# A change to a kernel

A Trainium2 kernel in raw Bass. Each change is traced through the code before it is run; then its result is given, and at the end why.

## The inputs

From the reference program:

~~~python
D_MODEL = 1024
BATCH = 1
SEQ = 256
DEPTH = 2
MIX_WIDTH = D_MODEL
SSD_HEADS = 8
SSD_HEAD_DIM = 64
SSD_INNER = SSD_HEADS * SSD_HEAD_DIM
SSD_GROUPS = 2
SSD_STATE = 128
SSD_CONV = 4
SSD_CHUNK = 256
SSD_XBC = SSD_INNER + 2 * SSD_GROUPS * SSD_STATE
SC_HEADS = 4
SC_HEAD_DIM = 64
SC_WIDTH = SC_HEADS * SC_HEAD_DIM
SC_CONV = 3
NSA_HEADS = 4
NSA_HEAD_DIM = 64
NSA_WIDTH = NSA_HEADS * NSA_HEAD_DIM
NSA_KV = NSA_HEAD_DIM
CMP_BLOCK = 32
CMP_STRIDE = 16
CMP_HIDDEN = 128
SEL_BLOCK = 64
SEL_TOPK = 16
SEL_LOCAL = 2
WINDOW = 512
Q_BLOCK = 128
ROPE_THETA = 10000.0
D_FF = 2752
FFN_CONV = 3
EPS = 1e-6
NEG = -1e30
FORCE = 1e9
IN_SIZES = (SSD_INNER, SSD_XBC, SSD_HEADS, SC_WIDTH, SC_WIDTH, SC_WIDTH, NSA_WIDTH,
            NSA_KV, NSA_KV, NSA_KV, NSA_KV, NSA_KV, NSA_KV, 3 * NSA_HEADS)
N_IN = sum(IN_SIZES)
GRID_W = 64
CTX_LEN = 256
N_MIXERS = 4
N_MOD = 9
D_FF_2 = 2816
ROPE_BASE = 10000.0
ROPE_DIM = 64
NEG_INF = -1e30
MLA_HEADS = 8
MLA_Q_RANK = 512
MLA_NOPE = 128
def setup_inputs(seed=0):
    out = dict(first_inputs(seed))
    for name, value in second_inputs(seed + 1).items():
        if name != "x":
            out[name + "_2"] = value
    return out
def setup_inputs(seed=0):
    import zlib
    import numpy as np
    out = dict(_drawn_inputs(seed))
    spreads = {}
    factors = {'ssd_d': 5.875,
     'ssd_norm_w': 3.509,
     'cmp_k_pos': 8.0,
     'cmp_v_pos': 8.0,
     'ffn_norm_w': 3.17,
     'ffn_conv_b': 3.16,
     'final_norm_w': 2.776,
     'mod_b_2': 2.872,
     'norm_g_2': 8.0,
     'final_norm_g_2': 2.802,
     'mla_q_norm_2': 8.0,
     'mla_kv_norm_2': 8.0,
     'swa_sink_2': 8.0}
    for name, (base, spread) in spreads.items():
        noise = np.random.default_rng([zlib.crc32(name.encode()), seed]).standard_normal(out[name].shape)
        drawn = base * np.exp(spread * noise) if base else spread * noise
        out[name] = jnp.asarray(drawn.astype(out[name].dtype))
    for name, factor in factors.items():
        out[name] = (out[name] * factor).astype(out[name].dtype)
    return out
~~~

## The kernel

This version passes the check below. Parts that the changes do not touch are left out, as marked.

~~~python
from contextlib import ExitStack
import concourse.bass as bass
import numpy as np
from concourse import mybir
F32 = mybir.dt.float32
F32R = mybir.dt.float32r
ALU = mybir.AluOpType
ACT = mybir.ActivationFunctionType
AXX = mybir.AxisListType.X
P = 128
DM = 1024
KD = DM // P
T = 256
EPS = 1e-6
NEG = -1e30
LAYERS = 2
# ... lines 17 to 20 left out
FF1, FF1_TILES = 2752, 22
FF1_UP = [f"l{_l}_up" for _l in range(LAYERS)]
CMP_BLOCK, CMP_STRIDE, N_CMP = 32, 16, 15
# ... lines 24 to 30 left out
RAW = 4
HALVES = 2
PANEL = 2048
HALF_FF = 11
DOWN = HALF_FF * P
RAW_W = T + 2
# ... lines 37 to 50 left out
IN_ORDER = (0, 1, 3, 7, 8, 9, 10, 11, 12, 5, 6, 4)
# ... lines 52 to 60 left out
SPLIT_AT = {}
# ... lines 62 to 67 left out
        SPLIT_AT[_at] = len(SPLIT_AT)
# ... lines 69 to 96 left out
ORDER, RAW_AT = [], {}
# ... lines 98 to 102 left out
    RAW_AT[_name, _n] = _k
# ... lines 104 to 109 left out
    out, at = {}, 0
# ... lines 111 to 126 left out
        self.at = {}
    def take(self, name, n):
        base = self.at.get(name, 0)
        self.at[name] = base + n
        return base
class Chain:
    def __init__(self, eng, sem):
        self.eng, self.sem, self.n = eng, sem, 0
    def __call__(self, ins):
        self.n += 1
        ins.then_inc(self.sem, 1)
        self.eng.wait_ge(self.sem, self.n)
def raw_slot(name, n):
    return RAW_AT[name, n] % RAW
def landed_value(name, n):
    return RAW_AT[name, n] // RAW * 16 + 16
# ... lines 143 to 145 left out
def ff1_pair(name, n):
    return name in FF1_UP and n == FF1_TILES - 1
def landed_part(name, n, x):
    first, blocks = half_used(name, n)
    if blocks:
        return x[:, 0:PANEL].rearrange("p (t k c) -> p t k c", t=2, k=KD)[:, :, :, 0:64]
    return x[:, 0:KD * P if first else panel_width(name, n)]
def split_part(name, n, x):
    first, blocks = half_used(name, n)
    at = KD * P if (name, n) == raws_of(name, 1)[-1] and name.endswith("_in") else 0
# ... lines 156 to 161 stand in the diff
def k_half(x, i):
    return x[:, 0:PANEL].rearrange("p (t k c) -> p t k c", t=2, k=KD)[:, :, i * (KD // 2):(i + 1) * (KD // 2), :]
def pair_tile_of(name, m):
    return name == "m1b_down" and m < KD - 1
def half_slot(name, n):
    return SPLIT_AT[name, n] % HALVES
def two_blocks(nc, xT, ctxT, params_d, consts_d, weights, out_d):
    ctx = ExitStack()
    with ctx:
        bytes_at = [nc.sbuf_base + 31 & ~31]
        def sb(name, shape, dt=F32, at=None):
            off = bytes_at[0] if at is None else at
            size = 4 * int(np.prod(shape[1:])) + 31 & ~31
            if at is None:
                bytes_at[0] += size
            assert off + size <= nc.sbuf_usable_end, name
            return nc.alloc_sbuf_tensor_at("sb_" + name, shape, dt, offset=off)
        sems = {}
        def S(name):
            if name not in sems:
                sems[name] = ctx.enter_context(nc.semaphore(name))
            return sems[name]
        raw = [sb(f"raw{s}", [P, PANEL]) for s in range(RAW)]
        w_hi = [sb(f"w_hi{s}", [P, PANEL], F32R) for s in range(HALVES)]
        w_lo = [sb(f"w_lo{s}", [P, PANEL], F32R) for s in range(HALVES)]
        res = sb("res", [P, KD, 2 * T])
        H = bytes_at[0]
# ... lines 189 to 194 stand in the diff
        turns = sb("turns", [P, 2, T], at=H + 20480)
        tpos = sb("tpos", [P, CMP_BLOCK * N_CMP + 20], at=H + 23552)
        tpos_of = tpos[:, 0:CMP_BLOCK * N_CMP].rearrange("p (c i n) -> p c i n", c=2, i=CMP_BLOCK // 2)
        kvr = sb("kvr", [P, T], at=H + 25600)
        kvv = sb("kvv", [P, T], at=H + 28672)
        sct = sb("sct", [P, 2, T], at=H + 26624)
# ... lines 201 to 218 left out
        rstd = sb("rstd", [P, 2 * T])
        rstd_of, rstd_squared = rstd[:, T:2 * T], sq_sum[:, T:2 * T]
        inv = {n: sb(f"inv{n}", [P, P]) for n in (1024, 512, 256)}
        A = bytes_at[0]
# ... lines 223 to 228 left out
        decays = [sb(f"decays{i}", [P, 2, 384], at=H + at) for i, at in enumerate((16384, 29696))]
# ... lines 230 to 233 left out
        prod = sb("prod", [P, 2 * T], at=A + 4096)
        ucv = sb("ucv", [P, 2, 2, 2 + T], at=A + 6144)
        products = sb("products", [P, DM], at=A + 6144)
# ... lines 237 to 243 stand in the diff
        hid_parts = sb("hid_parts", [P, P])
        pick = sb("pick", [P, 2, N_CMP])
        stat = sb("stat", [P, 2, 32])
# ... lines 247 to 253 left out
        bank = [ctx.enter_context(nc.psum_tensor(f"bank{b}", [P, 512], F32)) for b in range(8)]
# ... lines 255 to 265 left out
        U, at = region(0, U_TILES, UW)
        xc, at = region(at, 8, T)
        xdt, at = region(at, 2, INNER)
        yss = U[:, 0:4, PAD:UW]
        nsa_y = U[:, 4:6, PAD:UW]
        krq, at = region(at, 4, T)
        tm, at = region(at, 2, TM)
        acsT, at = region(at, T)
        nPCT, at = region(at, 2, P)
        lat_hi = sb("lat_hi", [P, 6, 512], F32R, at=M)
        lat_lo = [sb(f"lat_lo{i}", [P, 3, 512], F32R, at=H + 16384 * i + 10240) for i in range(2)]
        key_rope, at = region(6 * 512, 512)
# ... lines 278 to 288 left out
        sq_q, at = region(KD * 2 * T, 8, T)
        sq_qrot, at = region(at, 8, T)
        sq_k, at = region(at, SWA_KV, 512)
        sq_v, at = region(at, 4, T)
# ... lines 293 to 297 left out
            return pair_bank(p, 6) if p else bank[5]
        def lat_unit(u):
            p, b = u // 4, u % 4
# ... lines 301 to 310 stand in the diff
            q = (l * N_MOD + c) * KD + k
            return modT[:, q, s:s + 1]
        def ctx_scaled(k):
# ... lines 314 to 340 left out
        def _(sp):
            for q in (0, 2, 3):
                sp.dma_start(res[:, 2 * q:2 * q + 2, 0:T], xT[:, 2 * q:2 * q + 2, :]).then_inc(S(f"x_in{q}"), 16)
            sp.sem_inc(S("raw_free"), RAW)
            for k, (name, n, width) in enumerate(ORDER):
# ... lines 346 to 351 left out
                sp.wait_ge(S("raw_free"), k + 1)
                slot = raw_slot(name, n)
# ... lines 354 to 357 left out
                if begin:
                    sp.dma_start(raw[slot][:, 0:begin], src[:, 0:begin]).then_inc(S("front_landed"), 16)
                sp.dma_start(raw[slot][:, begin:width], src[:, begin:width]).then_inc(S(f"landed{slot}"), 16)
# ... lines 361 to 365 left out
        def _(pool):
# ... lines 367 to 375 left out
                    nc.gpsimd.tensor_tensor(cc, cc, U[:, U_SCH + t, PAD:UW], ALU.mult).then_inc(S("short_prod"), 1)
            def mixed_lows(l):
                for k, src, highs in ((6, nsa_y[:, 0, :], 1), (4, sct[:, 0, :], 3)):
# ... lines 379 to 393 stand in the diff
                    mixed_lows(i // 3)
        @block.tensor
        def _(pe):
# ... lines 397 to 400 left out
            def mm3(out, w, x, start, stop):
                (wh, wl), (xh, xl) = w, x
                mm(out, wh, xh, start, False)
                mm(out, wh, xl, False, False)
                return mm(out, wl, xh, False, stop)
            def mm_beside(out, w, pair, start, stop):
                wh, wl = w
                mm(out, wh, pair, start, False)
# ... lines 409 to 416 stand in the diff
                if k < KD // 2:
                    pe.wait_ge(S("entry_low"), ENTERED[name, n])
                else:
                    return panel(name, n)
                slot = half_slot(name, n)
                return w_hi[slot], w_lo[slot]
            def whole(name, n):
                slot = raw_slot(name, n)
                pe.wait_ge(S(f"landed{slot}"), landed_value(name, n))
                return raw[slot]
            def both(pair, *index):
                return tuple(x[index] for x in pair)
            def cols(w, a, n=P):
                return both(w, slice(None), slice(a, a + n))
# ... lines 431 to 533 left out
            def project_by_stream(name, ready):
# ... lines 535 to 537 left out
                for n in range(KD // 2):
                    w = panel(name, n)
                    for s, at in ((0, slice(0, T)), (1, slice(T, 2 * T))) if n == KD // 2 - 1 else ((0, slice(0, 2 * T)),):
                        for t in range(2):
# ... lines 542 to 556 left out
                            else:
                                last.then_inc(S("panels_used" if s and t else "part_done"), 1)
                return sums
            def down_by_stream(name, mid_base):
# ... lines 561 to 566 left out
                for m in range(KD):
# ... lines 568 to 574 left out
                    last.then_inc(S("panels_used" if m < KD - 2 else "part_done"), 1)
                for m in (KD - 2, KD - 1):
# ... lines 577 to 582 left out
                    last.then_inc(S("panels_used"), 1)
                return sums
            def project(name, N, ready):
                b = take("res_done", KD)
                h = h_of(N)
                for n in range(KD // 2):
                    w = panel(name, n)
                    for t in range(2):
# ... lines 591 to 598 left out
                        last.then_inc(S("panels_used" if t else "half_panel"), 1)
            def down(name, N, mid_base):
# ... lines 601 to 604 left out
                for n in range(KD * per):
# ... lines 606 to 609 left out
                    for k in range(HALF_FF):
# ... lines 611 to 615 left out
                        else:
                            last = mm3(bank[4 + m % 2][:, 0:N], cols(w, k * P), both(f, slice(None), at), *edges)
                    last.then_inc(S("panels_used"), 1)
            def up(name, count, N, sem, ready=None, first=0):
                b = take(sem, count)
                h = h_of(N)
                for n in range(first, count):
# ... lines 623 to 625 left out
                    for half in range(2):
                        o = bank[2 * (n % 2) + half][:, 0:N]
                        for k in range(KD):
                            if ready and n == half == 0:
                                ready(k)
                            last = mm3(o, cols(w, (half * KD + k) * P), both(h, slice(None), k), k == 0, k == KD - 1)
                    last.then_inc(S("panels_used"), 1)
                return b
            def ffn1_raw(l):
# ... lines 635 to 643 stand in the diff
                        pe.wait_ge(S("up_evac"), b + n - 1)
                    if n == 0:
# ... lines 646 to 658 stand in the diff
                b = take("ff_mid", FF2_TILES)
                def step(n, w, half, k):
                    return mm3(bank[2 * (n % 2) + half][:, 0:RAW_W], cols(w, (half * KD + k) * P),
                               [x[:, :] for x in raw_of(k, True)],
                               k == 0, k == KD - 1)
                for n in range(FF2_TILES):
                    w = panel(name + "_up", n)
                    if n >= 2:
                        pe.wait_ge(S("ff_mid"), b + n - 1)
                    if n == 0:
                        pe.wait_ge(S("shift_split"), 1)
                        for half in range(2):
                            for k in range(KD - 1):
                                ready(k)
                                step(n, w, half, k)
# ... lines 674 to 679 left out
                    last.then_inc(S("panels_used"), 1)
# ... lines 681 to 687 left out
            def mixers(l):
                L = f"l{l}"
# ... lines 690 to 694 left out
                if l:
                    pe.wait_ge(S("high"), SPLIT_AT[L + "_in", 0] + 1)
                for k in range(KD):
                    if l == 0 and k < KD - 2:
                        pe.wait_ge(S("front_high"), k // 2 + 1)
                    elif l == 0:
                        pe.wait_ge(S("high"), 1)
# ... lines 702 to 714 left out
                last.then_inc(S("panels_used"), 1)
                slot = half_slot(L + "_in", IN_ORDER[1])
                pe.wait_ge(S("high"), SPLIT_AT[L + "_in", IN_ORDER[1]] + 1)
# ... lines 718 to 732 left out
                last.then_inc(S("panels_used"), 1)
# ... lines 734 to 1053 left out
            def lat_flips(u):
                W = lat_unit(u)[3]
# ... lines 1056 to 1216 left out
        def _(act):
            take = Tally().take
            def run(out, in_, func, **kw):
                return nc.scalar.activation(out, in_, func, **kw)
            def panel_done(name, n):
                act.wait_ge(S("panels_used"), SPLIT_AT[name, n] + 1)
            def high(name, n):
# ... lines 1224 to 1230 left out
            def entry_high(name, n, i):
                slot = raw_slot(name, n)
# ... lines 1233 to 1287 left out
            def res_square(N, layers=False):
# ... lines 1289 to 1292 left out
                def tile(k):
# ... lines 1294 to 1296 left out
                    if layers:
                        run(h_thin[0][:, k, :], res[:, k, 0:T], ACT.Identity,
                            scale=par("attn_norm1", k, k + 1)).then_inc(S("norm_high"), 1)
# ... lines 1300 to 1367 left out
            def first_input():
                slot, s = raw_slot("l0_in", 0), half_slot("l0_in", 0)
                for i in range(4):
                    if i == 0:
                        act.wait_ge(S("front_landed"), 16)
                    if i == 2:
                        first_squared((KD - 2, KD - 1))
                        act.wait_ge(S(f"landed{slot}"), landed_value("l0_in", 0))
                    at = slice(*FRONT[i])
                    run(w_hi[s][:, at], raw[slot][:, at], ACT.Copy).then_inc(S("front_high" if i < 3 else "high"), 1)
# ... lines 1378 to 1385 left out
            def project_raw(name, after, gain, shifted=False):
# ... lines 1387 to 1389 left out
                def tile(k):
                    act.wait_ge(S("res_done"), b + k + 1)
                    run(raw_of(k, shifted)[0][:, 0:T], res[:, k, 0:T], ACT.Identity, scale=gain(k)).then_inc(S("norm_high"), 1)
# ... lines 1393 to 1398 left out
                high(after, 1)
# ... lines 1400 to 1408 left out
            def ffn1(l, after):
                name = f"l{l}"
                u = take("up_evac", FF1_TILES)
                p = take("product_ready", FF1_TILES)
                g = take("gate_ready", FF1_TILES)
                fh = hidden(f_hi, T)
# ... lines 1415 to 1420 stand in the diff
                    if k > 2:
                        act.wait_ge(S("sq_added"), ctx_adds + k - 2)
                    out = sq_sum if k == 0 else sq[:, k % 2, :]
# ... lines 1424 to 1427 left out
                def mid_high(n):
                    act.wait_ge(S("product_ready"), p + n + 1)
                    run(fh[:, n, :], prod[:, n % 2 * T:(n % 2 + 1) * T], ACT.Copy).then_inc(S("mid_high"), 1)
                def tile(n, ahead):
# ... lines 1432 to 1435 left out
                    act.wait_ge(S("up_evac"), u + n + 1)
                    pair = ff1_pair(name + "_up", n)
                    if pair:
                        act.wait_ge(S("pair_taps"), l + 1)
                    for half in range(1 if pair else 2):
# ... lines 1441 to 1446 stand in the diff
                        ctx_square(n - 12)
                sweep(name + "_up", FF1_TILES, tile, name + "_down")
                high(name + "_down", 2)
                gated(FF1_TILES - 1)
                mid_high(FF1_TILES - 1)
# ... lines 1452 to 1455 left out
            def down_to_streams(name, after):
# ... lines 1457 to 1461 left out
                def tile(k):
# ... lines 1463 to 1467 left out
                    run(out[:, T:2 * T], res[:, k, 0:T], ACT.Square, scale=par("final1", k, k + 1)).then_inc(S("norm_sq"), 1)
                def body(n, ahead):
                    if n == 0:
                        act.wait_ge(S("norm_sum"), c + 1)
                        run(rstd[:, T:2 * T], bank[7][:, T:2 * T], ACT.Sqrt, bias=eps[:, :]).then_inc(S("rms_done"), 1)
# ... lines 1473 to 1483 left out
                run(rstd[:, 0:T], bank[7][:, T:2 * T], ACT.Identity, bias=eps_squared[:, :]).then_inc(S("first_copy"), 1)
                act.wait_ge(S("first_mix"), 1)
                run(rstd[:, 0:T], rstd[:, 0:T], ACT.Sqrt).then_inc(S("rms_done"), 1)
                run(rstd[:, T:2 * T], bank[7][:, 0:T], ACT.Sqrt, bias=eps[:, :]).then_inc(S("rms_done"), 1)
# ... lines 1488 to 1511 left out
                sweep(name + "_up", FF2_TILES, tile, name + "_down")
# ... lines 1513 to 1522 left out
            def mixers(l):
                L = f"l{l}"
# ... lines 1525 to 1561 left out
                def conditions(first, end):
                    for i in range(first, end if l == 0 else first):
                        if i >= 8 and i % 4 == 0:
                            act.wait_ge(S("cond_spread"), i // 4 - 1)
                        run(cond_diag[:, i // 4 % 2, i % 4 * P:(i % 4 + 1) * P], ident, ACT.Copy,
                            scale=par("cond", i, i + 1)).then_inc(S("cond_diag"), 1)
# ... lines 1568 to 1628 left out
                def ssd_exp(t):
                    act.wait_ge(S("ssd_gap"), d + t + 1)
                    p = decays[t % 2][:, :, :]
                    run(p, p, ACT.Exp, scale=-1.0).then_inc(S("ssd_exp"), 1)
                def exps(u):
                    q, W, s = u % 2, nsa_unit(u)[3], stat[:, u % 2, :]
                    act.wait_ge(S("nsa_max"), n0 + u + 1)
                    for h2 in range(2):
                        for r in range(2):
                            p, at = nP[:, q, h2, r * W:(r + 1) * W], 3 * h2 + 1 + r
                            run(p, p, ACT.Exp, bias=s[:, 6 + at:7 + at], scale=0.125, accum_out=s[:, 12 + at:13 + at])
                    for h2 in range(2):
                        p = nPC[:, q, h2, 0:N_CMP]
                        last = run(p, p, ACT.Exp, bias=s[:, 6 + 3 * h2:7 + 3 * h2], scale=0.125)
                    last.then_inc(S("nsa_exp"), 1)
                def copies(u):
                    W = nsa_unit(u)[3]
# ... lines 1646 to 1650 left out
                    run(nPCT[0:N_CMP, :, :], bank[6 + u % 2][0:N_CMP, P:3 * P].rearrange("p (h t) -> p h t", h=2),
                        ACT.Copy).then_inc(S("nsa_turned"), 1)
                def out(u):
                    i, _, qs, _ = nsa_unit(u)
                    act.wait_ge(S("nsa_prod"), n0 + u + 1)
                    run(nsa_y[:, i, qs], bank[6 + u % 2][:, 0:P], ACT.Copy).then_inc(S("nsa_out"), 1)
                def nsa_high(i):
                    act.wait_ge(S("nsa_out"), n0 + 2 * i + 2)
                    run(h_thin[0][:, 6 + i, :], nsa_y[:, i, :], ACT.Copy).then_inc(S("mix_high"), 1)
                square_y, _ = square_apart(4, lambda k: yss[:, k, :], T, 1)
                head_sums = take("norm_sum", 0)
                def root_y():
                    act.wait_ge(S("norm_sum"), head_sums)
                    sums = bank[1][:, 0:8].rearrange("p (b c) -> p b c", b=2)[:, :, 0]
                    run(rstd[:, 0:2], sums, ACT.Sqrt, bias=eps[:, :]).then_inc(S("rms_done"), 1)
# ... lines 1666 to 1683 left out
                exps(1)
                out(0)
                exps(2)
                squares(0, 1, 2)
                evacuate(10)
# ... lines 1689 to 1697 stand in the diff
                panel_done(L + "_in", IN_ORDER[11])
                nsa_high(0)
                copies(3)
                for at, i in enumerate((1, 0)):
                    act.wait_ge(S("sc_ready"), 2 * l + at + 1)
                    run(h_thin[0][:, 4 + i, :], sct[:, i, :], ACT.Copy).then_inc(S("mix_high"), 1)
                high_y = take("ssd_scaled", 4)
                for k in range(4):
                    act.wait_ge(S("ssd_scaled"), high_y + k + 1)
                    run(h_thin[0][:, k, :], yss[:, k, :], ACT.Copy).then_inc(S("ssd_high"), 1)
# ... lines 1708 to 1711 left out
                project_raw(L + "_out", L + "_up", lambda k: par(f"ffn_norm{l}", k, k + 1))
# ... lines 1713 to 1732 left out
            def latents(n, i):
# ... lines 1734 to 1740 left out
                for k in (2 * n, 2 * n + 1):
                    run(lat_hi[:, k, :], lat[:, k, :], ACT.Copy).then_inc(S("q_high"), 1)
# ... lines 1743 to 1745 left out
            for k in range(2):
                act.wait_ge(S("lat_normed"), k + 1)
                run(lat_hi[:, 4 + k, :], lat[:, 4 + k, :], ACT.Copy).then_inc(S("kv_high"), 1)
# ... lines 1749 to 1752 left out
            run(key_rope, bank[2][:, :], ACT.Copy).then_inc(S("lat_evac"), 1)
# ... lines 1754 to 1757 left out
            def pair_evac(p, tiles):
                qn, qr, qrot, kn, vv = pairs[p % 2]
                dst = [kn[:, 0, :], kn[:, 1, :], vv[:, 0:2, :], vv[:, 2:4, :], qn[:, 0, :], qn[:, 1, :], qr]
                for t in tiles:
# ... lines 1762 to 1768 left out
                    run(dst[t], src, ACT.Copy).then_inc(S("pair_evac"), 1)
# ... lines 1770 to 1780 left out
            def lat_copy(u, h2):
                W = lat_unit(u)[3]
# ... lines 1783 to 1853 left out
            def swa_high(u):
                i, _, q, _ = swa_unit(u)
                act.wait_ge(S("swa_prod"), u + 1)
                run(h_thin[0][:, i, q], bank[6 + u % 2][:, 0:P], ACT.Copy).then_inc(S("swa_high"), 1)
# ... lines 1858 to 1871 left out
        def _(dve):
# ... lines 1873 to 1875 left out
            def panel_done(name, n):
                dve.wait_ge(S("panels_used"), SPLIT_AT[name, n] + 1)
            def low(name, n):
                dve.wait_ge(S("high"), SPLIT_AT[name, n] + 1)
                s = half_slot(name, n)
                for at in raws_of(name, n):
                    dve.wait_ge(S("raw_free"), RAW_AT[at] + RAW)
                    V.tensor_tensor(split_part(*at, w_lo[s]), landed_part(*at, raw[raw_slot(*at)]),
                                    split_part(*at, w_hi[s]).bitcast(F32), ALU.subtract).then_inc(S("raw_free"), 1)
            def front_low(name, i):
                if i == 0 and name == "l0_in":
                    dve.wait_ge(S("front_high"), 2)
                else:
                    dve.wait_ge(S("high"), SPLIT_AT[name, 0] + 1)
                if i:
                    dve.wait_ge(S("raw_free"), RAW_AT[name, 0] + RAW)
                s, at = half_slot(name, 0), slice(*FRONT_HALVES[i])
                V.tensor_tensor(w_lo[s][:, at], raw[raw_slot(name, 0)][:, at], w_hi[s][:, at].bitcast(F32),
                                ALU.subtract).then_inc(S("raw_free" if i else "front_low"), 1)
            def entry_low(name, n, i):
                if i == 0:
                    dve.wait_ge(S("entry_high"), ENTERED[name, n])
                else:
                    dve.wait_ge(S("high"), SPLIT_AT[name, n] + 1)
                    dve.wait_ge(S("raw_free"), RAW_AT[name, n] + RAW)
                s = half_slot(name, n)
                V.tensor_tensor(k_half(w_lo[s], i), k_half(raw[raw_slot(name, n)], i), k_half(w_hi[s], i).bitcast(F32),
                                ALU.subtract).then_inc(S("raw_free" if i else "entry_low"), 1)
            def mod_chunk(g):
                if g == 0:
                    dve.wait_ge(S("cond_act"), 4)
                slot = raw_slot("mod", g)
                dve.wait_ge(S(f"landed{slot}"), landed_value("mod", g))
                dve.wait_ge(S("raw_free"), RAW_AT["mod", g] + RAW)
# ... lines 1910 to 1912 left out
                dve.sem_inc(S("raw_free"), 1)
# ... lines 1914 to 1917 left out
            def mod_part(name, n, s):
# ... lines 1919 to 1921 left out
                slot = raw_slot("mod", g)
                if s == 0:
                    dve.wait_ge(S(f"landed{slot}"), landed_value("mod", g))
                else:
                    dve.wait_ge(S("raw_free"), RAW_AT["mod", g] + RAW)
                link(V.tensor_tensor_reduce(products[:, :], raw[slot][:, 0:DM], cond[:, s, :], 1.0,
                                            par("mod_b", g, g + 1), ALU.mult, ALU.add, modT[:, g, s:s + 1]))
                if s:
                    dve.sem_inc(S("raw_free"), 1)
            def sweep(name, count, body, after=None, defer=False):
# ... lines 1932 to 1938 stand in the diff
                            low(after, n + 2 - count)
                        if n < count - 1 or not defer:
                            chunks(name, n)
                    body(n, ahead)
            def mod_gain(l, j):
                q = (l * N_MOD + 3 * j + 1) * KD
                g = par("mod_norm", (3 * l + j) * KD, (3 * l + j + 1) * KD).unsqueeze(2).to_broadcast([P, KD, 2])
# ... lines 1946 to 1949 left out
            def rms(K, N):
                c = take("rms_done", 1)
                dve.wait_ge(S("rms_done"), c + 1)
                link(V.reciprocal(rstd[:, 0:N], rstd[:, 0:N]))
            def rms_by_token(i):
                c = take("rms_done", 1)
                dve.wait_ge(S("rms_done"), c + 1)
                V.reciprocal(rstd[:, 0:2], rstd[:, 0:2]).then_inc(S("rstd_ready"), 1)
# ... lines 1958 to 1961 left out
            def first_input():
# ... lines 1963 to 1977 left out
                dve.sem_inc(S("first_added"), 1)
# ... lines 1979 to 1981 left out
            def input_low(f, h, k, at, shift):
                hi, lo = (x[:, k, at] for x in h)
                if shift is None:
                    ins = V.tensor_tensor(lo, f, hi.bitcast(F32), ALU.subtract)
                else:
                    ins = V.scalar_tensor_tensor(lo, f, shift, hi.bitcast(F32), ALU.add, ALU.subtract)
                ins.then_inc(S("norm_split"), 1)
# ... lines 1989 to 2061 left out
            def add_tile(k, N, gate_of, at=None):
                src = bank[4 + k % 2] if at is None else at if gate_of else at(k)
                ins = residual_mod(k, src, *gate_of, N) if gate_of else residual_plain(k, src[:, 0:N])
                ins.then_inc(S("res_done"), 1)
# ... lines 2066 to 2089 left out
            def ffn1(l, after):
# ... lines 2091 to 2110 left out
                def pair_taps(n, j):
# ... lines 2112 to 2114 left out
                    V.scalar_tensor_tensor(c, ucv[:, j, 0, 1:1 + T], taps[:, 1:2], c, ALU.mult,
                                           ALU.add).then_inc(S("dve_tap"), 1)
                    dve.wait_ge(S("dve_tap"), steps + 3 * n + 2)
                    V.scalar_tensor_tensor(cva[gates, j, 1, :], ucv[values, j, 0, 0:T], taps[values, 0:1], c[values, :],
                                           ALU.mult, ALU.add).then_inc(S("dve_tap"), 1)
                    V.scalar_tensor_tensor(c[gates, :], ucv[gates, j, 0, 0:T], taps[gates, 0:1], c[gates, :],
                                           ALU.mult, ALU.add).then_inc(S("gate_ready"), 1)
                def tile(n, ahead):
# ... lines 2123 to 2135 stand in the diff
                    if n:
                        product(n - 1)
                    dve.wait_ge(S("conv_begun"), cb + n + 1)
                    if pair:
                        pair_taps(n, j)
                    else:
                        for tap in (1, 0):
                            for half in (1, 0):
                                c = cva[:, j, half, :]
                                w = params[:, w0 + 8 * n + 4 * half + tap:w0 + 8 * n + 4 * half + tap + 1]
                                ins = V.scalar_tensor_tensor(c, ucv[:, j, half, tap:tap + T], w, c, ALU.mult, ALU.add)
                                ins.then_inc(S("dve_tap" if tap or half else "gate_ready"), 1)
                            if tap:
                                dve.wait_ge(S("dve_tap"), steps + 3 * n + 2)
                    if n == FF1_TILES - 1:
                        mid_low(n - 1)
                    dve.wait_ge(S("dve_tap"), steps + 3 * n + 3)
                sweep(name + "_up", FF1_TILES, tile, name + "_down")
# ... lines 2154 to 2220 left out
            def shift_columns(l, c):
                q = (l * N_MOD + c) * KD
                hi, lo = (x[:, :, T:RAW_W] for x in raw_in)
                link(V.tensor_copy(hi, modT[:, q:q + KD - 1, :]))
                V.tensor_tensor(lo, modT[:, q:q + KD - 1, :], hi.bitcast(F32), ALU.subtract)
                hi, lo = (x[:, T:RAW_W] for x in raw_end)
                link(V.tensor_copy(hi, modT[:, q + KD - 1, :]))
                V.tensor_tensor(lo, modT[:, q + KD - 1, :], hi.bitcast(F32), ALU.subtract).then_inc(S("shift_split"), 1)
            def project_raw(name, after, gain, gate_of=None, at=None):
# ... lines 2230 to 2232 left out
                def raw_low(k):
                    dve.wait_ge(S("norm_high"), b + k + 1)
                    hi, lo = (x[:, 0:T] for x in raw_of(k, gate_of))
# ... lines 2236 to 2279 left out
                sweep(name + "_up", FF2_TILES, tile, name + "_down")
                mod_half(l, c)
                down(name + "_down", T, None, (l, c))
            def ffn2_wide(name, l, c, after, shift, **kw):
# ... lines 2284 to 2291 left out
                parts = take("part_done", 2)
                def landed(k, s):
# ... lines 2294 to 2307 left out
            def mixers(l):
# ... lines 2309 to 2361 left out
                def keys():
                    dve.wait_ge(S("rotated"), l + 1)
                    rs, xs = turned(U[:, U_KCVC:U_KS + 1:2, PAD:UW], 2)
                    if l == 0:
                        parts = ident.rearrange("p (c j n) -> p c j n", c=2, j=2)
# ... lines 2367 to 2375 left out
                def key_tiles(rs, xs):
# ... lines 2377 to 2380 left out
                    for c, kv in enumerate((kvr, kvv)):
                        tok = kv[:, :].rearrange("p (n j) -> p j n", j=CMP_STRIDE)
                        for half in range(2):
                            i = slice(8 * half, 8 * half + 8)
                            ps = par(f"pos{l}", 16 * c, 16 * c + 16)[:, i].unsqueeze(2).to_broadcast([P, 8, N_CMP])
                            ins = V.tensor_tensor(tpos_of[:, c, i, :], tok[:, 0:CMP_STRIDE:2, half:half + N_CMP], ps,
# ... lines 2387 to 2469 left out
                def maxes(u):
# ... lines 2471 to 2477 left out
                    for h2 in range(2):
                        ins = V.tensor_tensor_reduce(nPC[:, q, h2, 0:N_CMP], compressed(u)[:, N_CMP * h2:N_CMP * h2 + N_CMP],
# ... lines 2480 to 2482 left out
                def probs(u):
# ... lines 2484 to 2486 left out
                    for h2 in range(2):
                        p = nPC[:, q, h2, 0:N_CMP]
                        ins = V.tensor_tensor_reduce(p, p, keep[:, b, 0:N_CMP], 1.0, 0.0, ALU.mult, ALU.add,
# ... lines 2490 to 2495 left out
                    for h2 in range(2):
                        p = nPC[:, q, h2, 0:N_CMP]
                        V.tensor_scalar(p, p, s[:, 24 + 3 * h2:25 + 3 * h2], None, ALU.mult)
                        for r in range(2):
                            p, at = nP[:, q, h2, r * W:(r + 1) * W], 25 + 3 * h2 + r
                            ins = V.tensor_scalar(p, p, s[:, at:at + 1], None, ALU.mult)
                        ins.then_inc(S("nsa_probs"), 1)
# ... lines 2503 to 2511 left out
                def out(t):
                    dve.wait_ge(S("ssd_y"), d + t + 1)
                    if t == 2:
                        dve.wait_ge(S("in_evac"), e + 9)
                    link(V.scalar_tensor_tensor(yss[:, t, :], xc[:, t, :], par(f"d_skip{l}", t, t + 1),
                                                bank[6 + t % 2][:, 0:T], ALU.mult, ALU.add))
                    V.tensor_tensor(yss[:, t, :], yss[:, t, :], U[:, U_Z + t, PAD:UW], ALU.mult).then_inc(S("ssd_out"), 1)
# ... lines 2519 to 2526 left out
                for tb in range(2):
                    dve.wait_ge(S("x_turned"), 2 * l + tb + 1)
                    d8 = dt.rearrange("p (b h) -> p b h", b=2)[:, tb, :].unsqueeze(2).to_broadcast([P, HEADS, 64])
# ... lines 2530 to 2540 left out
                    mod_part("l1_in", IN_ORDER[7], 1)
                in_low(10)
                mats(2)
# ... lines 2544 to 2551 stand in the diff
                probs(1)
                in_low(11)
                probs(2)
                maxes(3)
# ... lines 2556 to 2565 stand in the diff
                dve.wait_ge(S("head_rstd_spread"), l + 1)
                y2 = take("ssd_high", 4)
                def scale_y(k):
                    V.scalar_tensor_tensor(yss[:, k, :], yss[:, k, :], par(f"ssd_norm{l}", k, k + 1), head_rstd,
# ... lines 2570 to 2596 left out
            def latent_split(k, hi, n, sem):
                dve.wait_ge(S(hi), n + 1)
# ... lines 2599 to 2617 left out
            def lat_max(u):
# ... lines 2619 to 2621 left out
                for h2 in range(2):
                    ins = V.tensor_tensor_reduce(latP[:, u % 2, h2, 0:W], bank[h2][:, 0:W], sq_sum[:, 0:W], 1.0, -3e38,
# ... lines 2624 to 2626 left out
            def lat_probs(u):
                W = lat_unit(u)[3]
# ... lines 2629 to 2665 left out
            parts = take("part_done", 3)
            def landed(k, s):
# ... lines 2668 to 2705 left out
            def swa_max(u):
# ... lines 2707 to 2709 left out
                for h2 in range(2):
                    ins = V.tensor_tensor_reduce(swS[:, u % 2, h2, :], bank[2 * (u % 2) + h2][:, :], sq[:, b, :], 1.0, -3e38,
# ... lines 2712 to 2767 left out
def constants():
    c = np.zeros((P, CONST_W), np.float32)
    def put(name, v):
        at, w = CONSTS[name]
# ... lines 2772 to 2779 left out
    half = 32
# ... lines 2781 to 2793 left out
    end = np.arange(16) * CMP_STRIDE + CMP_BLOCK - 1
# ... lines 2795 to 2805 left out
        at, w = PARAMS[name]
# ... lines 2807 to 2812 left out
    for name, first in MOD_FIRST.items():
# ... lines 2814 to 2898 left out
~~~

## The check

Each version is built for the chip and then run in the instruction-level simulator with its race detector on. The run must end, and the outputs must be finite and agree with the reference within bounds. A version can fail by a data race, a semaphore race, a deadlock, NaN or inf, wrong values, a read of memory that it has not written, or a refusal by the build. The simulator fills memory that was never written with NaN and refuses most reads of bytes that still belong to an earlier tile. The race detector takes semaphore waits and drains, with what follows from them, as order. Queue order serves between TensorE's matmuls and transposes, except in the row-tile case below; on another engine it does not order a compute instruction's write after an earlier compute instruction's read, whatever the distance. It also counts as data races, when nothing orders them, two engines on one PSUM bank and 32-partition quadrant, reads included; two matmuls from different row tiles of one tiling mode into one bank and quadrant; and two Pool instructions in which different Q7 cores both read or both write the same 16 partitions, the cores being counted from each operand's start partition. A wait on an engine's compute instruction covers its earlier compute instructions. Most reads of SBUF or PSUM bytes last written under another tensor's name are refused, padding included.

## Change 1, to the kernel above

~~~diff
--- before.py
+++ after.py
@@ -156,6 +156,9 @@
     if blocks:
         return x[:, at:at + KD * P].rearrange("p (k t c) -> p t k c", k=KD, t=2)
     return x[:, 0:KD * P if first else panel_width(name, n)]
+ADDED_LOWS = range(3, FF1_TILES - 1, 2)
+def low_is_added(name, n):
+    return name in FF1_UP and n in ADDED_LOWS
 ENTERED = [("mla_down", DOWN_ORDER[0]), ("mla_down", DOWN_ORDER[1]), ("m0b_up0", 1), ("m1a_up0", 0), ("m1a_up0", 1),
            ("swa_qkv", 0), ("swa_qkv", 1)]
 ENTERED = {at: i + 1 for i, at in enumerate(ENTERED)}
@@ -189,6 +192,8 @@
         bytes_at[0] += 32768
         h_wide = [sb(f"h_{n}", [P, KD, 2 * T], F32R, at=H + 16384 * i) for i, n in enumerate(("hi", "lo"))]
         h_thin = [sb(f"hx_{n}", [P, KD, T], F32R, at=H + 8192 * i) for i, n in enumerate(("hi", "lo"))]
+        raw_pair = sb("raw_pair", [P, KD - 1, 2, T], F32R, at=H + 16384)
+        spare_lo = sb("spare_lo", [P, PANEL], F32R, at=H + 8192)
         raw_in = [sb(f"raw_{n}", [P, KD - 1, RAW_W], F32R, at=H + 16384 + 7232 * i) for i, n in enumerate(("hi", "lo"))]
         ropet = sb("ropet", [P, 2, 2 * T], at=H + 16384)
         cbT = sb("cbT", [P, GROUPS, 384], at=H + 20480)
@@ -237,7 +242,7 @@
         raw_end = [sb(f"raw_end_{n}", [P, RAW_W], F32R, at=A + 6144 + 2048 * i) for i, n in enumerate(("hi", "lo"))]
         cond_diag = sb("cond_diag", [P, 2, 512], at=A + 4096)
         cva = sb("cva", [P, 2, 2, T], at=H)
-        raw_last = [sb(f"raw_last_{n}", [P, T], F32R, at=H + 4096 + 1024 * i) for i, n in enumerate(("hi", "lo"))]
+        raw_last = sb("raw_last", [P, 2, T], F32R, at=H + 4096)
         swS = sb("swS", [P, 2, 2, 512], at=A)
         swr = sb("swr", [P, 2, 2 * T], at=A)
         nPC = sb("nPC", [P, 2, 2, 16])
@@ -301,10 +306,18 @@
             return p, b, slice(b * P, (b + 1) * P), 512 if b < 2 else T
         def h_of(N):
             return h_wide if N > T else h_thin
+        def raw_beside(k):
+            return raw_last[:, :, :] if k == KD - 1 else raw_pair[:, k, :, :]
         def raw_of(k, shifted=False):
-            if k == KD - 1:
-                return raw_end if shifted else raw_last
-            return [x[:, k, :] for x in raw_in]
+            if not shifted:
+                return [raw_beside(k)[:, i, :] for i in range(2)]
+            return raw_end if k == KD - 1 else [x[:, k, :] for x in raw_in]
+        def up_bank(n, half):
+            return bank[(1, 3)[half] if n % 2 == 0 else (0, 2)[half]]
+        def lo_buffer(name, n):
+            if low_is_added(name, n) and n % 4 == 3:
+                return spare_lo
+            return w_lo[half_slot(name, n)]
         def hidden(half, N):
             return half[:, :].rearrange("p (n t) -> p n t", t=N)
         def mod(l, c, k, s):
@@ -379,15 +392,40 @@
                     pool.wait_ge(S("mix_high"), 4 * l + highs)
                     nc.gpsimd.tensor_tensor(h_thin[1][:, k, :], src, h_thin[0][:, k, :].bitcast(F32),
                                             ALU.subtract).then_inc(S("mixed_apart"), 1)
+            def low_begin(l, n):
+                name, i = FF1_UP[l], len(ADDED_LOWS) * l + ADDED_LOWS.index(n) + 1
+                pool.wait_ge(S("opposite"), i)
+                nc.gpsimd.dma_start(lo_buffer(name, n)[:, :], raw[raw_slot(name, n)][:, :],
+                                    accum_op=ALU.add).then_inc(S("low_added"), 16)
+            def low_end(l, n):
+                name, i = FF1_UP[l], len(ADDED_LOWS) * l + ADDED_LOWS.index(n) + 1
+                pool.wait_ge(S("low_added"), 16 * i)
+                pool.wait_ge(S("high"), SPLIT_AT[name, n] + 1)
+                pool.wait_ge(S("raw_free"), RAW_AT[name, n] + RAW)
+                pool.sem_inc(S("raw_free"), 1)
+            def added_lows(l, first, end):
+                for n in range(first, end, 2):
+                    low_begin(l, n)
+                    low_end(l, n)
             squares_at, added = 0, 0
             for i, (squares, adds, a, b) in enumerate(NORMS):
+                if i == 2:
+                    added_lows(0, 3, FF1_TILES - 1)
+                if i == 5:
+                    added_lows(1, 3, 15)
+                    low_begin(1, 15)
                 for k in range(1, adds + 1):
+                    if i == 5 and k in (2, 4):
+                        low_end(1, 13 + k)
+                        low_begin(1, 15 + k)
                     pool.wait_ge(S("norm_sq"), squares_at + k + 1)
                     if added:
                         pool.wait_ge(S("sq_added"), added)
                     nc.gpsimd.tensor_tensor(sq_sum[:, a:b], sq[:, k % 2, a:b], sq_sum[:, a:b],
                                             ALU.add).then_inc(S("sq_added"), 1)
                     added += 1
+                if i == 5:
+                    low_end(1, 19)
                 squares_at += squares
                 if i % 3 == 0 and i // 3 < LAYERS:
                     short_products(i // 3)
@@ -409,8 +447,7 @@
                 return mm(out[:, 0:T], wl, pair[:, 0, :], False, stop)
             def panel(name, n):
                 pe.wait_ge(S("raw_free"), RAW_AT[raws_of(name, n)[-1]] + 1 + RAW)
-                slot = half_slot(name, n)
-                return w_hi[slot], w_lo[slot]
+                return w_hi[half_slot(name, n)], lo_buffer(name, n)
             def panel_part(name, n, k):
                 if (name, n) not in ENTERED:
                     return panel(name, n)
@@ -635,9 +672,8 @@
                 name = f"l{l}_up"
                 ready = split_input(T)
                 b = take("up_evac", FF1_TILES)
-                def step(n, w, half, k, start):
-                    return mm3(bank[1 - n % 2][:, half * T:(half + 1) * T], cols(w, (half * KD + k) * P),
-                               [x[:, 0:T] for x in raw_of(k)], start, k == KD - 1)
+                def step(n, w, half, k):
+                    return mm_beside(up_bank(n, half)[:, :], cols(w, (half * KD + k) * P), raw_beside(k), k == 0, k == KD - 1)
                 for n in range(FF1_TILES):
                     w = panel(name, n)
                     if n >= 2:
@@ -646,13 +682,13 @@
                         for half in range(2):
                             for k in range(KD - 1):
                                 ready(k)
-                                step(n, w, half, k, half == k == 0)
+                                step(n, w, half, k)
                             if half == 0:
                                 norm(KD, T, 1024)
                         ready(KD - 1)
                     for half in range(1 if ff1_pair(name, n) else 2):
                         for k in range(KD) if n else (KD - 1,):
-                            last = step(n, w, half, k, k == 0)
+                            last = step(n, w, half, k)
                     last.then_inc(S("panels_used"), 1)
             def ffn2_raw(name):
                 ready = split_input(T)
@@ -1415,6 +1451,11 @@
                 w0 = PARAMS[f"ffn_conv{l}"][0]
                 if l == LAYERS - 1:
                     ctx_adds = take("sq_added", KD - 2)
+                def opposite(n):
+                    act.wait_ge(S("panels_used"), SPLIT_AT[name + "_up", n] - 3)
+                    slot = raw_slot(name + "_up", n)
+                    act.wait_ge(S(f"landed{slot}"), landed_value(name + "_up", n))
+                    run(lo_buffer(name + "_up", n)[:, :], raw[slot][:, :], ACT.Copy, scale=-1.0).then_inc(S("opposite"), 1)
                 def ctx_square(k):
                     if k == 0:
                         act.wait_ge(S("ctx_in"), 16)
@@ -1441,6 +1482,8 @@
                         w, c = (params[:, w0 + 8 * n + 4 * half + i:w0 + 8 * n + 4 * half + i + 1] for i in (2, 3))
                         last = run(cva[:, j, half, :], ucv[:, j, half, 2:2 + T], ACT.Identity, scale=w, bias=c)
                     last.then_inc(S("conv_begun"), 1)
+                    if low_is_added(name + "_up", n + 3):
+                        opposite(n + 3)
                     if n:
                         mid_high(n - 1)
                     if l == LAYERS - 1 and 12 <= n < 12 + KD:
@@ -1689,9 +1732,9 @@
                 copies(1)
                 squares(3)
                 ahead(10)
+                exps(3)
                 out(1)
                 copies(2)
-                exps(3)
                 run(root_warm[:, :], eps[:, :], ACT.Sqrt)
                 out(2)
                 root_y()
@@ -1932,7 +1975,8 @@
                 for n in range(count):
                     def ahead():
                         if n + 2 < count:
-                            low(name, n + 2)
+                            if not low_is_added(name, n + 2):
+                                low(name, n + 2)
                         elif after == "l1_in":
                             front_low(after, n + 2 - count)
                         elif after and (n == count - 2 or not defer):
@@ -2123,13 +2167,18 @@
                     j = n % 2
                     panel_done(name + "_up", n)
                     pair = ff1_pair(name + "_up", n)
-                    if pair:
-                        V.tensor_tensor(ucv[:, j, 0, 2:2 + T], bank[1 - j][:, 0:T], rstd[:, 0:T],
-                                        ALU.mult).then_inc(S("up_evac"), 1)
-                    else:
-                        r = rstd[:, 0:T].unsqueeze(1).to_broadcast([P, 2, T])
-                        V.tensor_tensor(ucv[:, j, :, 2:2 + T], bank[1 - j][:, :].rearrange("p (a t) -> p a t", a=2), r,
-                                        ALU.mult).then_inc(S("up_evac"), 1)
+                    for half in range(1 if pair else 2):
+                        u = ucv[:, j, half, 2:2 + T]
+                        V.tensor_copy(u, up_bank(n, half)[:, T:2 * T]).then_inc(S("low_part"), 1)
+                    parts = 2 * FF1_TILES - 1
+                    dve.wait_ge(S("low_part"), parts * l + min(2 * n + 2, parts))
+                    for half in range(1 if pair else 2):
+                        u = ucv[:, j, half, 2:2 + T]
+                        ins = V.tensor_tensor(u, up_bank(n, half)[:, 0:T], u, ALU.add)
+                    link(ins)
+                    u = ucv[:, j, 0:1 if pair else 2, 2:2 + T]
+                    r = rstd[:, 0:T].unsqueeze(1).to_broadcast([P, 1 if pair else 2, T])
+                    V.tensor_tensor(u, u, r, ALU.mult).then_inc(S("up_evac"), 1)
                     if n >= 2:
                         mid_low(n - 2)
                     ahead()
@@ -2544,8 +2593,8 @@
                 out(1)
                 mats(3)
                 scale_in(9)
+                out(2)
                 probs(0)
-                out(2)
                 maxes(1)
                 out(3)
                 maxes(2)
@@ -2556,10 +2605,10 @@
                 short_conv(0)
                 short_conv(1)
                 probs(3)
+                low(f"l{l}_out", 0)
                 roots = take("rms_done", 1)
                 dve.wait_ge(S("rms_done"), roots + 1)
                 V.reciprocal(rstd[:, 0:2], rstd[:, 0:2]).then_inc(S("head_rstd_ready"), 1)
-                low(f"l{l}_out", 0)
                 scale_in(11)
                 short_gate(1)
                 short_gate(0)
~~~

### Trace

1. Hunks in order.
 - `ADDED_LOWS` is range(3, 21, 2) = 3,5,…,19, nine panels per layer.
 - New SBUF names: `raw_pair` at H+16384, `spare_lo` at H+8192, and `raw_last` as one [P,2,T] tile at H+4096.
 - `raw_beside`, `raw_of`, `up_bank` (even n: banks 1,3; odd n: banks 0,2) and `lo_buffer` (n%4==3: `spare_lo`, else `w_lo`).
 - Pool gains `low_begin`/`low_end` (semaphores `opposite`, `low_added`, `high`, `raw_free`), run at NORMS i==2 and i==5.
 - PE: `panel` returns `lo_buffer`, and `step` uses `mm_beside`.
 - Act: `opposite(n+3)` in tile n, and `exps(3)` moved earlier.
 - DVE: `low` is skipped for added panels. Evacuation becomes copy, add, multiply with `low_part`. `out(2)` and `low(out,0)` move.

2. Space. `raw_pair` is 7·2·256·4 = 14336 B and ends at H+30720. The old `raw_in` pair reaches H+30848, so the footprint is not larger. `spare_lo` covers H+8192 to H+16384, above `cva` (to H+4096) and `raw_last` (to H+6144). It overlaps the low half of `h_thin`, whose last PE readers are the out projection. `opposite(3)` waits `panels_used >= SPLIT_AT[up,3] - 3 = SPLIT_AT[up,0]`, so every out panel is finished. That overlap is ordered.

3. Low buffer rotation. Panel 5 writes the odd `w_lo`, last used by panel 1; its wait is SPLIT[2], which covers panel 1. Panel 7 writes `spare_lo`, last read by panel 3; its wait is SPLIT[4], which covers 3. Panel 19 writes `spare_lo`, last read by 15; its wait SPLIT[16] covers 15. Panel 21 goes through DVE `low` into odd `w_lo`, last read by 17, behind `high(21)`. No overwrite is early.

4. The accumulating DMA. Act writes −round(raw) as F32R and the DMA adds raw, giving raw−hi. The Trainium skill's page on DMA bandwidth and descriptors puts both accumulate and cast on the GpSimd queue, and this DMA is issued there. It also says nothing holds the accumulated bytes between read and write. Pool waits `opposite` before issuing and `low_added` ≥ 16·i before freeing, and only one such DMA is in flight. For panel 3 of layer 0, i=1 and the wait is 16; for panel 19 of layer 1, i=18 and the wait is 288. No mixing of counts.

5. PSUM. Each half owns a full bank, so `start` at k==0 clears only its own group. Columns 0:T hold wh·xh + wl·xh and T:2T hold wh·xl; the DVE sum equals the old three-term product. Tile n reuses the banks of n−2 after `up_evac` ≥ b+n−1, which follows both DVE reads. The add has one PSUM input. The bank used by `norm` is in lines left out.

6. `low_part`. Layer 0 adds 2 per tile for n=0..20 (42) and 1 for n=21, total 43 = 2·22−1. The waits are 2, 4, …, 42, 43, then 43+2 in layer 1. `link(ins)` separates add from multiply. Nothing is stale.

7. Which norm is i==5? `ffn1` at l==1 takes `ctx_adds = take("sq_added", KD - 2)`, six adds, and Act issues `ctx_square(n - 12)` for n=12..19. The interleave at k in (2,4), followed by `low_end(1, 19)`, matches this context norm. Layer 0's attention norm uses DVE's `first_added`, consistent with i==2 being layer 1's attention norm. Then `added_lows(0, …)` precedes nothing that layer 0's up projection needs.

8. Layer 0, middle trip. `low_end(0,7)` needs `opposite(7)` (Act tile 4), `high(7)` and the `raw_free` of panel 6 (DVE step 4). DVE step 6 calls `low(8)`, which waits for panel 7. Both prerequisites come from earlier trips, so this runs.

9. Layer 1, i==5, first trips. `added_lows(1,3,15)` handles 3..13, then `low_begin(15)` needs `opposite(15)` from Act tile 12. Add k=1 waits `norm_sq` ≥ squares_at+2, i.e. `ctx_square(1)`, at the end of Act tile 13. Then `low_end(15)`. DVE step 14 calls `low(16)`, needing panel 15 freed. Act tile 13 needs only `product(12)` from DVE step 13. That closes for the printed `low` calls; the mod `chunks` at step 13 are in lines left out.

10. Middle trip. `low_end(17)` stands at the top of k=4, after add k=3, which waits for `ctx_square(3)` in Act tile 15. DVE step 16 calls `low(18)`, needing 17 freed. Act tile 15 needs `product(14)` from DVE step 15. This clears too.

11. Last trip. `low_end(1, 19)` stands after the k loop, so after k=6. Add k=6 waits `norm_sq` ≥ squares_at+7, the seventh square, `ctx_square(6)`, issued when n−12=6: Act tile 18.

 Act tile 18 runs `mid_high(17)` before `ctx_square(6)`. It waits `product_ready` ≥ p+18, which is DVE's `product(17)`.

 DVE step 18 runs copy/add/multiply, `mid_low(16)`, `ahead()`, and only then `product(17)`. In `ahead()`, n+2=20 is even, hence not in `ADDED_LOWS`, so `low(name, 20)` runs. It waits `raw_free >= RAW_AT[at] + RAW`, which needs panel 19 released.

 Panel 19 is released only by Pool's `pool.sem_inc(S("raw_free"), 1)` in `low_end(1,19)`. The cycle: DVE `low(20)` → Pool `low_end(19)` → Pool add 6 → Act `ctx_square(6)` → Act `mid_high(17)` → DVE `product(17)`, behind `low(20)`.

12. Can something else break it? `raw_free` is strictly in order: each releaser first waits for all earlier releases, so no later increment can stand in. `norm_sq` comes from Act squares in program order, and the next one is the blocked one. If adds were at most 5, add 5 would need only `ctx_square(5)` in tile 17 and the loop would close; but `KD - 2` is 6. If i==5 were instead the layer's own ffn norm, `added_lows` would stand ahead of the adds that `rstd` needs, and that also hangs.

13. Remaining moves. `low(out,0)` before the `rms_done` wait needs `high(out,0)`, whose issuing line is not printed; Act's `ahead(10)` precedes `root_y()`. For `exps(3)` and `out(2)`, the PE order is left out.

14. Weighing: buffers, banks and arithmetic hold up as printed. The four-engine cycle in layer 1 at panel 19 rests on program order and exact counts, so it holds on every schedule. The forecast is a hang there.

Verdict before the run: it deadlocks (chance of passing: 8 in 100).

### Result

The version deadlocked.

~~~text
DeadlockException: Deadlock detected!
simulate(): machine quiescent with 13 timeline(s) still parked — deadlock:
  Core 0: ACT waits for DVE, DVE waits for PL, PL waits for ACT.
  Core 0: ACT is stuck at I-16675 (Activation, kernel.py:1256): product_ready (Sem218) is 39 and must be >= 40. DVE I-20284 (TensorTensor, kernel.py:2149) would add 1, but comes 1 instruction after I-20282, where DVE is stuck; 4 more instructions would add to it.
  Core 0: DVE is stuck at I-20282 (TensorTensor, kernel.py:1926): raw_free (Sem103) is 111 and must be >= 112. PL I-1236 (EventSemaphore, just before kernel.py:424) would add 1, but comes 3 instructions after I-1231, where PL is stuck; 329 more instructions would ad
~~~

## Trying a fix

Step 11 found it. ACT's 39 against 40 is 22 plus 18, `product(17)` of layer 1; DVE's 111 against 112 is `low(20)` wanting panel 19; PL is at add 6. The release must precede add 6, as panels 15 and 17 precede adds 2 and 4.

~~~diff
--- before.py
+++ after.py
@@ -419,4 +419,6 @@
                         low_end(1, 13 + k)
                         low_begin(1, 15 + k)
+                    if i == 5 and k == 6:
+                        low_end(1, 19)
                     pool.wait_ge(S("norm_sq"), squares_at + k + 1)
                     if added:
@@ -425,6 +427,4 @@
                                             ALU.add).then_inc(S("sq_added"), 1)
                     added += 1
-                if i == 5:
-                    low_end(1, 19)
                 squares_at += squares
                 if i % 3 == 0 and i // 3 < LAYERS:
~~~

Panel 19 is now freed after add 5, which needs only `ctx_square(5)` in Act tile 17 and `product(16)` in DVE step 17. Panel 18 was freed in DVE step 16, so `low(20)` can proceed and `product(17)` follows. The order of releases and all counts stay the same. The remaining risk is a race or collision that the hang hid, in the new buffers or banks beside left-out lines; passing is more likely than not. Chance of passing: 85 in 100.

The patched version passed the check.

The run confirms that freeing panel 19 ahead of add 6 ends the hang and that no race shows in the simulator; the patched version was not run on a chip. The patch cures the fault and keeps every part of the change. Its price is one more order: add 6 now also waits for the release of panel 19. Panels 15 and 17 already had their releases inside the loop. No other place needs mending.

## Why change 1 failed

The deciding rule comes from the code: each engine's stream stops at an unmet wait, so a release behind that wait cannot be reached. Before the change, DVE's own `low(name, n + 2)` freed each panel of these sweeps from panel 2 on, in the queue that later waited for it, and no printed release stood behind Pool's adds. The Trainium skill's page on debugging hangs lists an unsatisfiable set of semaphore waits as a cause of hangs, so a chip would hang too (not run).

The trace in hindsight. Step 11 decided it, and its chain is the message's cycle. Step 14 is false in "four-engine cycle": ACT, DVE and Pool are three, and PE takes no part. Step 7's reading of i==5 rested on the unprinted `NORMS`; the stuck engines support it. Its reading of i==2 stays a guess, and step 12's alternative hang was not tested. Steps 5, 9 and 13 left open `norm`'s bank, the `chunks`, and `high(out,0)` with the PE order. The patched version passed with `up_bank` and the moved `exps(3)`, `out(2)` and `low` calls kept, which settles those doubts in the simulator.

To carry over. When a buffer release moves to another engine whose queue also carries other waits, trace for each release the waits that precede it on that queue, and check that none of their producers needs work queued behind a wait for that release; do the last trip too.
